# A change to a kernel

A Trainium2 kernel in raw Bass. Each change is traced through the code before it is run; then its result is given, and at the end why.

## The inputs

From the reference program:

~~~python
D_MODEL = 1024
BATCH = 1
SEQ = 256
DEPTH = 2
HEAD_DIM = 64
ATT_HEADS = D_MODEL // 128
ATT_WIDTH = ATT_HEADS * HEAD_DIM
DILATED_CONFIGS = ((128, 1), (512, 4), (2048, 16))
BLOCK = 128
ROPE_THETA = 10000.0
RWKV_HEAD = 64
RWKV_HEADS = D_MODEL // 128
RWKV_WIDTH = RWKV_HEADS * RWKV_HEAD
DECAY_LORA = 64
AAA_LORA = 64
GATE_LORA = 128
RWKV_COLS = 3 * RWKV_WIDTH + DECAY_LORA + AAA_LORA + GATE_LORA
GMLP_CHUNK = 128
GMLP_GROUPS = 8
GMLP_WIDTH = D_MODEL // 2
GMLP_GROUP_DIM = GMLP_WIDTH // GMLP_GROUPS
N_BRANCH = 3
IN_COLS = 3 * ATT_WIDTH + RWKV_COLS + 2 * GMLP_WIDTH + N_BRANCH * D_MODEL
D_FF = 2816
CONV_WIDTH = 3
RMS_EPS = 1e-6
LN_EPS = 1e-5
GN_EPS = 64e-5
NSA_HEADS = 8
NSA_GROUPS = 2
NSA_HPG = NSA_HEADS // NSA_GROUPS
NSA_DH = 64
CMP_BLOCK = 32
CMP_STRIDE = 16
CMP_HIDDEN = 256
SEL_BLOCK = 64
SEL_TOPN = 16
WINDOW = 512
Q_BLOCK = 64
GLA_HEADS = 4
GLA_DK = 128
GLA_DV = 256
GLA_RANK = 16
GLA_TAU = 16.0
GLA_CHUNK = 64
REL_BUCKETS = 32
EPS = 1e-6
def setup_inputs(seed=0):
    out = dict(first_inputs(seed))
    for name, value in second_inputs(seed + 1).items():
        if name != "x":
            out[name + "_2"] = value
    return out
def setup_inputs(seed=0):
    import zlib
    import numpy as np
    out = dict(_drawn_inputs(seed))
    spreads = {}
    factors = {'rwkv_w_up': 5.965,
     'rwkv_a0': 7.378,
     'rwkv_k_k': 4.948,
     'rwkv_k_a': 3.848,
     'rwkv_gn_w': 6.13,
     'rwkv_gn_b': 8.0,
     'gmlp_ln_g': 8.0,
     'gmlp_ln_b': 44.264,
     'gmlp_b_s': 4.614,
     'ffn_conv_b': 6.586,
     'cmp_pos_k_2': 4.334,
     'gla_a_b_2': 2.988}
    for name, (base, spread) in spreads.items():
        noise = np.random.default_rng([zlib.crc32(name.encode()), seed]).standard_normal(out[name].shape)
        drawn = base * np.exp(spread * noise) if base else spread * noise
        out[name] = __import__('jax').numpy.asarray(drawn.astype(out[name].dtype))
    for name, factor in factors.items():
        out[name] = (out[name] * factor).astype(out[name].dtype)
    return out
~~~

## The kernel

This version passes the check below. Parts that the changes do not touch are left out, as marked.

~~~python
from contextlib import ExitStack, contextmanager
import numpy as np
import concourse.bass as bass
from concourse import mybir
ALU = mybir.AluOpType
ACT = mybir.ActivationFunctionType
AX = mybir.AxisListType
F32 = mybir.dt.float32
F32R = mybir.dt.float32r
P = 128
TOK = 256
NT = TOK // P
# ... lines 13 to 17 left out
WIDTH = HEADS * DH
NB = WIDTH // P
D_FF = 2816
NF = D_FF // P
RWKV_COLS = 3 * WIDTH + 64 + 64 + 128
NZ = RWKV_COLS // P
# ... lines 24 to 38 left out
GH, GV = 4, 256
NG = GH * GV // P
CONSTS = ["ident", "blockones", "ones", "strict_up", "incl_up", "strict_lo"] + [f"level{i}" for i in range(6)] + ["lower0", "upper"]
def shape_constants():
# ... lines 43 to 45 left out
    m = {"ident": r == c, "blockones": (r // DH) == (c // DH), "ones": np.ones((P, P), bool),
# ... lines 47 to 72 left out
        self.sem, self.base = sem, 0
    def at(self, n):
        return self.base + n
class Steps(Signal):
# ... lines 77 to 79 left out
    def did(self, ins):
        ins.then_inc(self.sem, 1)
        self.base += 1
        return ins
    def settle(self, eng):
        eng.wait_ge(self.sem, self.moving + self.base)
# ... lines 86 to 91 left out
    steps.moving = it * per
    yield
    assert steps.base - start == per, (steps.base - start, per)
    steps.moving = 0
def repeat(eng, n, unroll, step, peel=0, steps=None, per=0):
# ... lines 97 to 100 left out
    if turns >= 2:
        with eng.Fori(0, turns) as it:
# ... lines 103 to 110 left out
class Program:
# ... lines 112 to 123 left out
    def flag(self, name):
        if name not in self.flags:
            self.flags[name] = Signal(self.sem(name))
        return self.flags[name]
    def all_flags(self):
        return [self.pe_steps, self.act_steps, self.dve_steps, self.pool_steps] + self.slot_landed + list(self.flags.values())
# ... lines 130 to 137 left out
def phase_end(block, k):
    k.phase += 1
    arrived = k.flag("phase_arrived")
    def meet(eng):
        eng.drain().then_inc(arrived.sem, 1)
        eng.wait_ge(arrived.sem, 4 * k.phase)
    @block.tensor
    def _(pe):
        meet(pe)
    @block.scalar
    def _(act):
        meet(act)
    @block.vector
    def _(dve):
        meet(dve)
    @block.gpsimd
    def _(pool):
        meet(pool)
# ... lines 156 to 174 left out
def split_low(eng, k, n, parity):
# ... lines 176 to 178 left out
    eng.wait_ge(k.flag("split_high").sem, n + 1)
    eng.tensor_tensor(k.low[slot][:], k.slots[slot][:], k.high[slot][:].bitcast(F32),
                      ALU.subtract).then_inc(k.flag("split_low").sem, 1)
# ... lines 182 to 190 left out
def bank_wait(eng, k, i, evac):
    for name in ("act_evac", "dve_evac"):
        s = k.flag(name)
        if name in evac:
            v = s.base + i - 1
            if not isinstance(i, int) or v > 0:
                eng.wait_ge(s.sem, v)
        elif isinstance(i, int) and i == 0 and s.base > 0:
            eng.wait_ge(s.sem, s.base)
def product(block, k, kind, width, groups, ktiles=KD, moving=None, stationary=None,
# ... lines 201 to 229 left out
    def program(eng, fn, s, split, st, per_steps):
        def read_out(i, j):
            eng.wait_ge(used.sem, i * per + (first + per))
            fn(i, j, k.pair[(group0 + j) % 2]).then_inc(s.sem, 1)
        def step(i, j):
            for h in range(per):
                if split:
                    split(eng, k, i * per + (first + h + 1), first + j * per + h + 1)
                if fn and h == 0 and j >= 1:
                    read_out(i - 1, j - 1)
        repeat(eng, groups, unroll, step, peel=max(peel, 1), steps=st, per=per_steps)
# ... lines 241 to 244 left out
    def _(eng):
        program(eng, act, k.flag("act_evac"), split_high, None, 0)
    @block.vector
    def _(eng):
        if dve or low == "vector":
            program(eng, dve, k.flag("dve_evac"), split_low if low == "vector" else None, k.dve_steps, dve_per)
    @block.gpsimd
    def _(eng):
        if low == "gpsimd":
            program(eng, None, None, split_low, None, 0)
# ... lines 255 to 258 left out
def ffn_order(pairs, downs):
    out = list(pairs[0])
    for i in range(1, len(pairs)):
        out += list(pairs[i]) + [downs[i - 1]]
    return out + [downs[-1]]
def ffn(block, k, add, conv=None):
# ... lines 265 to 326 left out
    def _(dve):
        def step(i, j):
# ... lines 329 to 332 left out
            if conv:
# ... lines 334 to 339 left out
                for s in (1, 2):
                    k.dve_steps.settle(dve)
# ... lines 342 to 352 left out
            k.dve_steps.settle(dve)
# ... lines 354 to 356 left out
            k.dve_steps.settle(dve)
            v.tensor_tensor(k.hid_low[:, j % 2, :], y, k.hid_high[:, j % 2, :].bitcast(F32), ALU.subtract
# ... lines 359 to 369 left out
def turn(block, k, src, ntiles, dst=None):
# ... lines 371 to 376 left out
    bank = lambda n: k.bank[4 + n][:, :].rearrange("p (b t) -> p b t", b=4)
    @block.tensor
    def _(pe):
        for n, (t, b) in enumerate(batches):
            for i in range(4):
                c = (4 * b + i) * P
                ins = nc.tensor.transpose(k.bank[4 + n][:, i * P:(i + 1) * P], src[:, t, c:c + P], k.c("ident"))
            ins.then_inc(turned.sem, 1)
    @block.scalar
    def _(act):
        for n, (t, b) in enumerate(batches):
            if dst is None:
                act.wait_ge(turned.sem, turned.at(n + 1))
                nc.scalar.copy(part(k.h_high, t, b), bank(n)).then_inc(high.sem, 1)
            elif n % 2 == 0:
                act.wait_ge(turned.sem, turned.at(n + 1))
                nc.scalar.copy(part(dst, t, b), bank(n))
    @block.vector
    def _(dve):
        for n, (t, b) in enumerate(batches):
            if dst is None:
                dve.wait_ge(high.sem, high.at(n + 1))
                nc.vector.tensor_tensor(part(k.h_low, t, b), bank(n), part(k.h_high, t, b).bitcast(F32), ALU.subtract)
            elif n % 2 == 1:
                dve.wait_ge(turned.sem, turned.at(n + 1))
                nc.vector.tensor_copy(part(dst, t, b), bank(n))
    turned.base += len(batches)
    if dst is None:
        high.base += len(batches)
def operand(block, k, src, half, free):
# ... lines 407 to 409 left out
    def _(act):
        act.wait_ge(used.sem, free)
        k.nc.scalar.copy(part(k.h_high), src).then_inc(high.sem, 1)
    @block.vector
    def _(dve):
        dve.wait_ge(high.sem, high.at(1))
        k.nc.vector.tensor_tensor(part(k.h_low), src, part(k.h_high).bitcast(F32), ALU.subtract).then_inc(low.sem, 1)
    @block.tensor
    def _(pe):
        pe.wait_ge(low.sem, low.at(1))
    high.base += 1
    low.base += 1
def rms_norm(block, k, gain, shift=None, eps=RMS_EPS, after=None):
# ... lines 423 to 425 left out
    def _(act):
# ... lines 427 to 430 left out
        nc.scalar.activation(k.stat[:, 4:6], k.stat[:, 2:4], ACT.Sqrt).then_inc(rooted.sem, 1)
# ... lines 432 to 434 left out
    def _(dve):
# ... lines 436 to 438 left out
        k.dve_steps.did(nc.vector.reciprocal(k.stat[:, 6:8], k.stat[:, 4:6]))
        k.dve_steps.settle(dve)
# ... lines 441 to 443 left out
        if shift is not None:
            k.dve_steps.settle(dve)
            for t in range(NT):
                k.dve_steps.did(nc.vector.tensor_tensor(k.xn[:, t, :], k.xn[:, t, :], shift, ALU.add))
# ... lines 448 to 452 left out
        self.tile, self.size, self.at = tile, size, 0
# ... lines 454 to 463 left out
def attention(block, k, qkv, yT):
# ... lines 465 to 472 left out
    S = a.take(HEADS, NT, TOK)
# ... lines 474 to 479 left out
    def rotate(op, steps, eng, t):
        src = qkv[:, t, 0:2 * WIDTH].rearrange("p (h x d) -> p x h d", h=16, x=2)
        dst = rot[:, t, :].rearrange("p (h x d) -> p x h d", h=16, x=2)
        cos = k.cos[:, t, :].unsqueeze(1).to_broadcast([P, 16, 32])
        sin = k.sin[:, t, :].unsqueeze(1).to_broadcast([P, 16, 32])
        for x, second in ((0, ALU.subtract), (1, ALU.add)):
            steps.did(op(part[:, t, 0], src[:, x], cos, ALU.mult))
            steps.did(op(part[:, t, 1], src[:, 1 - x], sin, ALU.mult))
            steps.settle(eng)
            steps.did(op(dst[:, x], part[:, t, 0], part[:, t, 1], second))
            steps.settle(eng)
    @block.vector
    def _(dve):
        rotate(nc.vector.tensor_tensor, k.dve_steps, dve, 0)
    @block.gpsimd
    def _(pool):
        rotate(nc.gpsimd.tensor_tensor, k.pool_steps, pool, 1)
# ... lines 497 to 508 left out
    def out(act, b):
        act.wait_ge(mixed.sem, mixed.at(2 * b + 2))
        nc.scalar.copy(yT[:, b, :], k.bank[4 + b % 2][:, 0:TOK]).then_inc(yread.sem, 1)
    @block.tensor
    def _(pe):
# ... lines 514 to 519 left out
        for h in range(HEADS):
# ... lines 521 to 523 left out
            for i, (t, s) in enumerate(((0, 0), (1, 0), (1, 1))):
                ins = nc.tensor.transpose(k.bank[6 + h % 2][:, i * P:(i + 1) * P], S[:, h, t, s * P:(s + 1) * P],
                                          k.c("ident"))
# ... lines 527 to 531 left out
    def _(dve):
# ... lines 533 to 551 left out
        k.dve_steps.settle(dve)
        nc.vector.reciprocal(rec[:, 0:16], tot[:, 0:16]).then_inc(rec_ready.sem, 1)
# ... lines 554 to 564 left out
    def _(act):
# ... lines 566 to 572 left out
                n = (t + 1) * P
                ins = nc.scalar.activation(S[:, h, t, 0:n], S[:, h, t, 0:n], ACT.Copy,
                                           scale=rec[:, 2 * h + t:2 * h + t + 1])
            ins.then_inc(scaled[0].sem, 1)
        for h in range(0, HEADS, 2):
            act.wait_ge(pturned.sem, pturned.at(h + 1))
            nc.scalar.copy(PT[:, h, :], k.bank[6 + h % 2][:, 0:384]).then_inc(pread[0].sem, 1)
            if h >= 2:
                out(act, h // 2 - 1)
        out(act, NB - 1)
    for s, n in ((scored, 16), (took, 16), (maxed, 16), (powered, 16), (rec_ready, 1), (scaled[0], 4), (scaled[1], 4),
                 (pturned, 8), (pread[0], 4), (pread[1], 4), (mixed, 8), (yread, 4)):
# ... lines 585 to 591 stand in the diff
    def _(pe):
        for t in range(NT):
            for b in range(NB):
                ins = nc.tensor.transpose(k.bank[4 + t][:, b * P:(b + 1) * P], src[:, b, t * P:(t + 1) * P], k.c("ident"))
            ins.then_inc(turned.sem, 1)
    @block.scalar
    def _(act):
        for t in range(NT):
            act.wait_ge(turned.sem, turned.at(t + 1))
            nc.scalar.copy(dst[:, t, :], k.bank[4 + t][:, :]).then_inc(read.sem, 1)
    turned.base += NT
    read.base += NT
    phase_end(block, k)
def delta_rule(block, k, AR, BT, KT, Btok, Ktok, Vtok, S, W, U, ends, y):
    nc, v, big = k.nc, k.nc.vector, k.big
    steps = k.dve_steps
    LEVELS = range(1, 6)
    wide8 = lambda x: x.rearrange("p (h t) -> p h t", h=HEADS)
    L, AK, RB, RK, Z, X, T = (k.arena.tile[:, k.gram_at + n * D:k.gram_at + (n + 1) * D] for n in range(7))
    AV = k.xn[:, 0, 0:WIDTH]
    over = lambda m, n=HEADS: k.c(m).unsqueeze(1).to_broadcast([P, n, P])
    head = lambda h: slice(64 * (h % 2), 64 * (h % 2) + 64)
    hp = lambda h: slice(((h % 2) * NB + h // 2) * P, ((h % 2) * NB + h // 2 + 1) * P)
    hv = lambda h: slice(h * DH, (h + 1) * DH)
    side = lambda x: slice(x * 512, (x + 1) * 512)
    heads = lambda x: range(x, HEADS, 2)
    grams, masked = k.flag("grams_done"), k.flag("grams_masked")
    lz, t_ready, second, z_added = (k.flag(n) for n in ("lz_done", "t_ready", "z_products", "z_added"))
# ... lines 620 to 627 left out
    def _(pe):
        for t in range(NT):
            tt = slice(t * P, (t + 1) * P)
            A_ = lambda h: AR[head(h), h // 2, 0, tt]
            R_ = lambda h: AR[head(h), h // 2, 1, tt]
            B_ = lambda h: BT[head(h), h // 2, tt]
            K_ = lambda h: KT[head(h), h // 2, tt]
# ... lines 635 to 648 left out
            for n, level in enumerate(LEVELS):
# ... lines 650 to 665 left out
                if level == 5:
                    for h in range(HEADS):
                        ins = nc_matmul(k, k.bank[7][:, hv(h)], AK[:, hp(h)], Vtok[:, t, hv(h)], True, True)
                    ins.then_inc(av.sem, 1)
            pe.wait_ge(z_added.sem, z_added.at(t * 10 + 10))
            for c in chunks(t):
# ... lines 672 to 674 left out
                for h in range(HEADS):
                    ins = nc_matmul(k, k.bank[h % 2][rows, (h // 2) * DH:(h // 2 + 1) * DH],
                                    AR[head(h), h // 2, 0, tokens(c)], now[head(h), h // 2, :], True, True)
                ins.then_inc(as_done.sem, 1)
                for h in range(HEADS):
                    ins = nc_matmul(k, k.bank[5][head(h), (h // 2) * 64:(h // 2) * 64 + 64], Ktok[rows, t, hv(h)],
                                    Vtok[rows, t, hv(h)], True, True)
# ... lines 682 to 689 left out
                for h in range(HEADS):
                    ins = nc_matmul(k, k.bank[6][head(h), (h // 2) * 64:(h // 2) * 64 + 64], now[head(h), h // 2, :],
                                    AR[head(h), h // 2, 1, tokens(c)], True, True)
                ins.then_inc(rs_done.sem, 1)
                pe.wait_ge(u_ready.sem, u_ready.at(c + 1))
                for h in range(HEADS):
                    ins = nc_matmul(k, k.bank[4][head(h), (h // 2) * 64:(h // 2) * 64 + 64], Btok[rows, t, hv(h)],
                                    U[rows, hv(h)], True, True)
                ins.then_inc(bu_done.sem, 1)
            for h in range(HEADS):
                o = k.bank[7][head(h), (h // 2) * P:(h // 2 + 1) * P]
                nc_matmul(k, o, U[:, hv(h)], RB[:, hp(h)], True, False)
                ins = nc_matmul(k, o, Vtok[:, t, hv(h)], RK[:, hp(h)], False, True)
            ins.then_inc(inner_done.sem, 1)
    @block.vector
    def _(dve):
        for t in range(NT):
# ... lines 707 to 711 left out
            steps.settle(dve)
            v.tensor_tensor(wide8(Z), wide8(Z), over("ident"), ALU.add)
            v.tensor_tensor(wide8(X), wide8(X), over("ident"), ALU.add).then_inc(masked.sem, 1)
            for n, dst, m in ((3, AK, "strict_up"), (4, RB, "incl_up")):
                dve.wait_ge(grams.sem, grams.at(5 * t + n))
                v.tensor_tensor(wide8(dst), wide8(big[n - 1]), over(m), ALU.mult)
# ... lines 718 to 732 left out
            for c in chunks(t):
# ... lines 734 to 743 left out
                steps.settle(dve)
# ... lines 745 to 748 left out
                steps.settle(dve)
# ... lines 750 to 753 left out
            yt = flat4(y)[:, :, t * P:(t + 1) * P]
            dve.wait_ge(rs_read.sem, rs_read.at(2 * t + 2))
            dve.wait_ge(inner_done.sem, inner_done.at(t + 1))
            v.tensor_tensor(yt, yt, flat4(k.bank[7]), ALU.add).then_inc(inner_read.sem, 1)
    @block.scalar
    def _(act):
        for t in range(NT):
            act.wait_ge(av.sem, av.at(t + 1))
            nc.scalar.copy(AV, k.bank[7]).then_inc(av_read.sem, 1)
            for c in chunks(t):
                act.wait_ge(rs_done.sem, rs_done.at(c + 1))
                nc.scalar.copy(flat4(y)[:, :, tokens(c)], k.bank[6][:, 0:256].rearrange("p (b t) -> p b t", b=NB)
# ... lines 766 to 769 left out
        s.base += NT * n
def rwkv(block, k, zT, wide, scratch, keep, yT):
    nc, v = k.nc, k.nc.vector
    steps = k.dve_steps
    AR, BT, KT, g, bonus, Btok, Ktok, Vtok, y, S, W, U, ends = keep
    T2, T3, T4, small = scratch
    T0, T1, T5 = (flat4(x) for x in (k.xn[:, 0, :], k.xn[:, 1, :], y))
    T2, T3, T4 = flat4(T2), flat4(T3), flat4(T4)
    T0f = k.xn[:, 0, :]
    diff = k.arena.tile[:, k.tok_at:k.tok_at + NZ * TOK].rearrange("p (b t) -> p b t", t=TOK)
    R, K, V = zT[:, 0:4, :], zT[:, 4:8, :], zT[:, 8:12, :]
    th, sgx = small[:, 0:TOK], small[:, TOK:2 * TOK]
    lora, g_up = wide[:, 0:WIDTH], wide[:, WIDTH:2 * WIDTH]
# ... lines 783 to 809 stand in the diff
            nc_matmul(k, o, k.c("ones")[0:1, :], k.w0[0:1, :], False, True)
# ... lines 811 to 816 stand in the diff
        nc.scalar.activation(T0f, big[0], ACT.Sigmoid)
        for b in range(NB):
            nc.scalar.activation(T1[:, b, :], four(1)[:, b, :], ACT.Sigmoid, bias=blk("a0", b))
    @block.vector
    def _(dve):
        v.tensor_copy(g, big[2])
        for b in range(NB):
            steps.did(v.tensor_scalar(T5[:, b, :], K[:, b, :], blk("k_k", b), None, ALU.mult))
    phase_end(block, k)
    @block.tensor
    def _(pe):
        for n, m in ((0, "incl_up"), (1, "strict_up")):
            for b in range(NB):
                for t in range(NT):
                    nc_matmul(k, four(n)[:, b, t * P:(t + 1) * P], T0f[:, t * WIDTH + b * P:t * WIDTH + (b + 1) * P],
                              k.c(m), True, True)
    @block.vector
    def _(dve):
        v.tensor_tensor(diff[:, 0:4, :], T5, T5, ALU.mult)
        for b in range(NB):
            steps.did(v.tensor_scalar(diff[:, 4 + b, :], T1[:, b, :], -1.0, blk("k_a", b), ALU.add, ALU.mult))
        steps.settle(dve)
        v.scalar_tensor_tensor(K, diff[:, 4:8, :], 1.0, K, ALU.add, ALU.mult)
    phase_end(block, k)
    @block.tensor
    def _(pe):
        for half in range(2):
            nc_matmul(k, big[2][:, half * 512:(half + 1) * 512], k.c("blockones"),
                      diff[:, 2 * half:2 * half + 2, :].rearrange("p b t -> p (b t)"), True, True)
    @block.scalar
    def _(act):
        nc.scalar.activation(T2, four(0), ACT.Exp, scale=-DECAY)
        nc.scalar.activation(T3, four(0), ACT.Exp, scale=DECAY)
        nc.scalar.activation(T4, four(1), ACT.Exp, scale=-DECAY)
    @block.vector
    def _(dve):
        steps.did(v.tensor_tensor(T0, R, K, ALU.mult))
        steps.settle(dve)
        for b in range(NB):
            v.tensor_scalar(T0[:, b, :], T0[:, b, :], blk("r_k", b), None, ALU.mult)
    phase_end(block, k)
    @block.tensor
    def _(pe):
        for half in range(2):
            nc_matmul(k, big[3][:, half * 512:(half + 1) * 512], k.c("blockones"), T0f[:, half * 512:(half + 1) * 512],
                      True, True)
    @block.scalar
    def _(act):
        nc.scalar.activation(diff[:, 4:8, :], four(2), ACT.Sqrt)
    @block.gpsimd
    def _(pool):
        nc.gpsimd.tensor_copy(ends, T2[:, :, CHUNK - 1:TOK:CHUNK])
# ... lines 869 to 893 stand in the diff
    def head_sum(x):
        @block.tensor
        def _(pe):
            for half in range(2):
                nc_matmul(k, big[0][:, half * 512:(half + 1) * 512], k.c("blockones"), x[:, half * 512:(half + 1) * 512],
                          True, True)
        phase_end(block, k)
    head_sum(y)
    @block.vector
    def _(dve):
        steps.did(v.scalar_tensor_tensor(y, big[0], -1.0 / DH, y, ALU.mult, ALU.add))
        steps.settle(dve)
        v.tensor_tensor(T0f, y, y, ALU.mult)
# ... lines 907 to 909 left out
    def _(dve):
        v.tensor_scalar(T0f, big[0], 1.0 / DH, GN_EPS, ALU.mult, ALU.add)
    phase_end(block, k)
    @block.scalar
    def _(act):
        nc.scalar.activation(T0f, T0f, ACT.Sqrt)
    phase_end(block, k)
    @block.vector
    def _(dve):
        steps.did(v.reciprocal(T0f, T0f))
        steps.settle(dve)
        steps.did(v.tensor_tensor(y, y, T0f, ALU.mult))
        steps.settle(dve)
        for b in range(NB):
            steps.did(v.tensor_scalar(flat4(y)[:, b, :], flat4(y)[:, b, :], blk("gn_w", b), blk("gn_b", b), ALU.mult, ALU.add))
        steps.settle(dve)
        steps.did(v.tensor_tensor(y, y, bonus, ALU.add))
        steps.settle(dve)
        v.tensor_tensor(yT, flat4(y), flat4(g), ALU.mult)
    phase_end(block, k)
def flat4(x):
    return x.rearrange("p (b t) -> p b t", b=NB)
def gmlp(block, k, uv, w_s, yT):
    nc, v = k.nc, k.nc.vector
    steps = k.dve_steps
# ... lines 935 to 937 left out
    def _(pool):
        nc.gpsimd.tensor_tensor(w_s.rearrange("p (g i) -> p g i", g=HEADS), w_s.rearrange("p (g i) -> p g i", g=HEADS),
                                k.c("upper").unsqueeze(1).to_broadcast([P, HEADS, P]), ALU.mult)
    @block.vector
    def _(dve):
        for t in range(NT):
            steps.did(v.tensor_reduce(k.stat[:, t:t + 1], vv(t), AX.X, ALU.add))
        steps.settle(dve)
        steps.did(v.tensor_scalar(k.stat[:, 2:4], k.stat[:, 0:2], -1.0 / WIDTH, None, ALU.mult))
        steps.settle(dve)
# ... lines 948 to 951 left out
    def _(act):
        for t in range(NT):
            nc.scalar.activation(k.xn[:, t, 0:WIDTH], vv(t), ACT.Square, accum_out=k.stat[:, t:t + 1])
    phase_end(block, k)
    @block.vector
    def _(dve):
        v.tensor_scalar(k.stat[:, 2:4], k.stat[:, 0:2], 1.0 / WIDTH, LN_EPS, ALU.mult, ALU.add)
    phase_end(block, k)
    @block.scalar
    def _(act):
        nc.scalar.activation(k.stat[:, 4:6], k.stat[:, 2:4], ACT.Sqrt)
    phase_end(block, k)
    @block.vector
    def _(dve):
        steps.did(v.reciprocal(k.stat[:, 6:8], k.stat[:, 4:6]))
        steps.settle(dve)
        for t in range(NT):
            steps.did(v.scalar_tensor_tensor(vv(t), vv(t), k.stat[:, 6 + t:7 + t], ln_g, ALU.mult, ALU.mult))
        steps.settle(dve)
# ... lines 971 to 974 left out
    def _(pe):
        for t in range(NT):
            for g in range(HEADS):
                nc_matmul(k, k.bank[4 + t][:, g * 64:(g + 1) * 64], w_s[:, g * P:(g + 1) * P],
                          uv[:, t, WIDTH + g * 64:WIDTH + (g + 1) * 64], True, True)
    phase_end(block, k)
    @block.vector
    def _(dve):
        for t in range(NT):
            for g in range(HEADS):
                u = uv[:, t, g * 64:(g + 1) * 64]
                v.scalar_tensor_tensor(u, k.bank[4 + t][:, g * 64:(g + 1) * 64], k.col["b_s"][:, g:g + 1], u, ALU.add,
# ... lines 987 to 990 left out
def chunk_arrays():
# ... lines 992 to 998 left out
    def ffn(a, g, d):
        return ffn_order(list(zip(channel(a), channel(g))), [tiles(d[r:r + 2 * P]) for r in range(0, D_FF, 2 * P)])
# ... lines 1001 to 1008 left out
FIRST_COLS = {"c": KD, "mu": NZ, "a0": NB, "k_k": NB, "k_a": NB, "r_k": NB, "gn_w": NB, "gn_b": NB,
              "conv_w": 3 * NF, "conv_b": NF, "b_s": HEADS}
FIRST_WIDE = {"lora": WIDTH, "g_up": WIDTH, "w_s": HEADS * P}
def first_small(v, l):
    col = lambda a: a.reshape(-1, P).T
    cols = [col(v["c"][0]), col(v["rwkv_mu"][l]), col(v["rwkv_a0"][l]), col(v["rwkv_k_k"][l]), col(v["rwkv_k_a"][l]),
            col(v["rwkv_r_k"][l].reshape(-1)), col(v["rwkv_gn_w"][l]), col(v["rwkv_gn_b"][l]),
            col(v["ffn_conv_w"][l].reshape(-1)), col(v["ffn_conv_b"][l]), v["gmlp_b_s"][l].T]
# ... lines 1017 to 1022 left out
    out, at = {}, 0
# ... lines 1024 to 1027 left out
def modulation(block, k, weights, cact, rowb, ring, sums):
# ... lines 1029 to 1034 left out
    def _(sp):
        for n in range(groups * KD):
            if n >= ADA_SLOTS:
                sp.wait_ge(used.sem, n + 1 - ADA_SLOTS)
            sp.dma_start(ring[n % ADA_SLOTS], weights[n]).then_inc(landed[n % ADA_SLOTS].sem, 16)
    @block.vector
    def _(dve):
        dve.wait_ge(c_ready.sem, c_ready.at(1))
        for n in range(groups * KD):
# ... lines 1044 to 1046 left out
            if kt == 0:
# ... lines 1048 to 1053 left out
                k.dve_steps.settle(dve)
# ... lines 1055 to 1070 left out
    def copy_out(act, g):
        act.wait_ge(summed.sem, first_sum + g + 1)
        for half in range(2):
            at = g * SLOT + half * D
            ins = nc.scalar.copy(mod_flat(k)[:, at:at + D], both(g)[half])
        ins.then_inc(copied.sem, 1)
    @block.scalar
    def _(act):
        for g in range(groups - 1):
            copy_out(act, g)
    @block.vector
    def _(dve):
        dve.wait_ge(copied.sem, copied.at(1))
# ... lines 1084 to 1090 left out
def first_layer(block, k, A, l):
    nc = k.nc
    a = k.arena
    a.at = 0
# ... lines 1095 to 1105 left out
    def _(act):
        act.dma_start(k.cols1[:], row("cols1").rearrange("a p n -> (a p) n")).then_inc(k.flag("cols_landed").sem, 16)
        for dst, src in ((rowb[0:1, :], row("rows1")[:, 0:6 * D]), (k.w0[0:1, :], row("rows1")[:, 6 * D:6 * D + WIDTH]),
                         (spread, row("spread1")[:, 0:2 * D].partition_broadcast(P).rearrange("p a n -> p (a n)"))):
            act.dma_start(dst, src).then_inc(small.sem, 16)
        act.wait_ge(k.flag("cols_landed").sem, 16)
        nc.scalar.activation(cact, k.col["c"], ACT.Silu).then_inc(k.flag("c_ready").sem, 1)
# ... lines 1113 to 1116 left out
    def scale_gain(scale, n):
        @block.vector
        def _(dve):
            k.dve_steps.did(nc.vector.scalar_tensor_tensor(mod[:, scale, :], mod[:, scale, :], 1.0,
                                                           spread[:, n * D:(n + 1) * D], ALU.add, ALU.mult))
            k.dve_steps.settle(dve)
# ... lines 1123 to 1126 left out
    def _(act):
        split_high(act, k, 0, 0)
    @block.vector
    def _(dve):
        split_low(dve, k, 0, 0)
    turn(block, k, k.xn, KD)
    phase_end(block, k)
    a.at = body
    att = a.take(NT, 3 * WIDTH)
    product(block, k, "token", 512, 3, stationary=tok,
            act=lambda i, j, ps: nc.scalar.copy(att[:, 0, i * 512:(i + 1) * 512], ps[:, 0, :]),
# ... lines 1138 to 1141 left out
    a.at = body
    AR = mod[:, 0:2, :].rearrange("p m n -> p (m n)").rearrange("p (b x t) -> p b x t", b=NB, x=2)
    BT, KT = a.take(NB, TOK), a.take(NB, TOK)
    g, bonus = (yT[:, n * NB:(n + 1) * NB, :].rearrange("p b t -> p (b t)") for n in (2, 1))
    k.tok_at = a.at
    Btok, Ktok, Vtok = (a.take(NT, WIDTH) for _ in range(3))
# ... lines 1148 to 1150 left out
    zT = a.take(NZ, TOK)
# ... lines 1152 to 1155 left out
    def _(act):
        act.dma_start(lora, row("wide1")[:, :, 0:2 * WIDTH].rearrange("a p n -> (a p) n")).then_inc(small.sem, 16)
    small.base += 16
    zcopy = lambda f: lambda i, j, ps: f(zT[:, 2 * i:2 * i + 2, :].rearrange("p b t -> p (b t)"), ps[:, 0, :])
    product(block, k, "channel", 256, NZ // 2, moving=k.h_parts, unroll=8, act=zcopy(nc.scalar.copy))
    @block.tensor
    def _(pe):
        pe.wait_ge(small.sem, small.base)
    phase_end(block, k)
    rwkv(block, k, zT, lora, scratch, (AR, BT, KT, g, bonus, Btok, Ktok, Vtok, y, S, W, U, ends), yT[:, NB:2 * NB, :])
    a.at = body
# ... lines 1167 to 1169 left out
    def _(act):
        act.dma_start(k.ln, row("spread1")[:, 2 * D:2 * D + 2 * WIDTH].partition_broadcast(P).rearrange("p a n -> p (a n)")
                      ).then_inc(small.sem, 16)
        act.dma_start(w_s, row("wide1")[:, :, 2 * WIDTH:].rearrange("a p n -> (a p) n")).then_inc(small.sem, 16)
        act.wait_ge(small.sem, small.base + 32)
# ... lines 1175 to 1180 left out
    a.at = body
    gates = a.take(NT, 3 * D)
    product(block, k, "token", 512, 6, stationary=tok, act=both(lambda o, i: nc.scalar.activation(o, i, ACT.Sigmoid), gates))
# ... lines 1184 to 1194 left out
    def merge(op, steps, eng, t):
        for n in (1, 2):
            steps.did(op(gates[:, t, 0:D], gates[:, t, 0:D], gates[:, t, n * D:(n + 1) * D], ALU.add))
            steps.settle(eng)
    @block.vector
    def _(dve):
        merge(nc.vector.tensor_tensor, k.dve_steps, dve, 0)
    @block.gpsimd
    def _(pool):
        merge(nc.gpsimd.tensor_tensor, k.pool_steps, pool, 1)
# ... lines 1205 to 1212 left out
    a.at = body
    k.ffn_act, k.ffn_conv = a.take(2, 512), a.take(2, 512)
    ffn(block, k, lambda dve, half, ps: gated_add(k, half, ps, mod[:, 5, :]),
        conv=(k.col["conv_w"].rearrange("p (j b) -> p j b", j=3), k.col["conv_b"]))
    phase_end(block, k)
def gated_add(k, i, ps, gate):
# ... lines 1219 to 1221 left out
    k.dve_steps.settle(k.nc.vector)
    for t in range(NT):
        ins = k.nc.vector.tensor_tensor(k.x[:, t, cols], k.x[:, t, cols], k.xn[:, t, cols], ALU.add)
# ... lines 1225 to 1249 left out
    a.at = 0
# ... lines 1251 to 1253 left out
    def _(dve):
        dve.wait_ge(loaded.sem, 32)
        for h in range(HEADS):
            v.tensor_scalar(cols[0:32, h, :], k.c("ones")[0:32, :], table[0:32, h:h + 1], None, ALU.mult)
        v.memset(line[:, :, TOK:512], NEG)
    phase_end(block, k)
    @block.tensor
    def _(pe):
        for h in range(HEADS):
            nc_matmul(k, k.bank[h][:, 0:TOK], cols[0:32, h, :], onehot[0:32, :], True, True)
    phase_end(block, k)
    @block.vector
    def _(dve):
        for h in range(HEADS):
            v.tensor_copy(line[:, h, 0:TOK], k.bank[h][:, 0:TOK])
# ... lines 1269 to 1278 left out
    k.arena.at = 0
# ... lines 1280 to 1288 left out
def compress(block, k, pairs, keysT, values):
# ... lines 1290 to 1310 left out
    def _(act):
        nc.scalar.copy(parts[0], whole)
    phase_end(block, k)
    @block.vector
    def _(dve):
        v.tensor_tensor(parts[1], whole, parts[0].bitcast(F32), ALU.subtract)
# ... lines 1317 to 1329 left out
    def _(act):
        for c in range(first + 1, first + 5):
            split_high(act, k, c, c)
    @block.vector
    def _(dve):
        for c in range(first + 1, first + 5):
            split_low(dve, k, c, c)
# ... lines 1337 to 1339 left out
    def _(act):
        for n in range(2):
            nc.scalar.activation(hid_tok[0:2 * NC, n, :], k.bank[4 + n][0:2 * NC, 0:2 * P], ACT.Silu)
    phase_end(block, k)
    @block.tensor
    def _(pe):
        for n in range(2):
            for hb in range(2):
                at = (2 * n + hb) * 2 * NC
                nc.tensor.transpose(k.bank[7][:, at:at + 2 * NC], hid_tok[0:2 * NC, n, hb * P:(hb + 1) * P],
                                    k.c("ident")[0:2 * NC, 0:2 * NC])
    phase_end(block, k)
    @block.vector
    def _(dve):
        v.tensor_copy(hid.rearrange("p n b c -> p (n b c)"), k.bank[7][:, 0:8 * NC])
# ... lines 1355 to 1365 left out
    def _(dve):
        for half in range(2):
            v.tensor_copy(keysT[half * 64:half * 64 + 64, 0:2 * NC], k.bank[4][0:64, 0:2 * NC])
        v.tensor_copy(values[0:NC, :], k.bank[5][0:NC, 0:2 * DH])
    phase_end(block, k)
    a.at = mark
def nsa(block, k, qT, keysT, valuesT, kc, vc, gates, oT):
# ... lines 1373 to 1375 left out
    S = a.take(HEADS, NT, 2 * TOK)
# ... lines 1377 to 1424 left out
    def _(dve):
        k.dve_steps.did(v.reciprocal(k.rec[:, 0:48], k.tot[:, 0:48]))
        k.dve_steps.settle(dve)
        v.tensor_tensor(k.rec[:, 0:48], k.rec[:, 0:48], gates, ALU.mult)
# ... lines 1429 to 1432 left out
    base = lambda h: 4 * (h % 2)
# ... lines 1434 to 1446 left out
    def _(pe):
        for h in range(HEADS):
# ... lines 1449 to 1453 left out
            for n in range(2):
                for i, (t, s) in enumerate(((0, 0), (1, 0), (1, 1))):
                    nc.tensor.transpose(k.bank[base(h) + n][:, i * P:(i + 1) * P],
                                        S[:, h, t, n * TOK + s * P:n * TOK + (s + 1) * P], k.c("ident"))
            for t in range(NT):
                ins = nc.tensor.transpose(k.bank[base(h) + 2][0:NC, t * P:(t + 1) * P], C[:, h, t, 0:NC], k.c("ident"))
# ... lines 1460 to 1463 left out
    def out(act, b):
        act.wait_ge(mixed.sem, mixed.at(2 * b + 2))
        nc.scalar.copy(oT[:, b, :], k.bank[3 + 4 * (b % 2)][:, 0:TOK]).then_inc(yread.sem, 1)
    @block.scalar
    def _(act):
# ... lines 1469 to 1473 left out
        for h in range(HEADS):
# ... lines 1475 to 1479 left out
            nc.scalar.copy(PT[:, h % 2, 0, :], k.bank[base(h)][:, 0:384]).then_inc(pread[0].sem, 1)
# ... lines 1481 to 1503 left out
    a.at = mark
def gla(block, k, qT, kT, vb, rb, alT, gain, oT):
    nc, v = k.nc, k.nc.vector
    steps = k.dve_steps
# ... lines 1508 to 1512 left out
    qd, ks = a.take(GH, TOK), a.take(GH, TOK)
    kst, AT = a.take(NT, WIDTH), a.take(NT * GH, P)
# ... lines 1515 to 1518 left out
    def _(pe):
        for t in range(NT):
            d = big[0][:, t * WIDTH:(t + 1) * WIDTH]
            nc_matmul(k, d, alT[0:16, t * P:(t + 1) * P], k.a_w2[0:16, :], True, False)
            nc_matmul(k, d, k.c("ones")[0:1, :], k.w0[0:1, :], False, True)
    phase_end(block, k)
    @block.scalar
    def _(act):
        k.act_steps.did(nc.scalar.activation(ex, big[0], ACT.Abs))
        k.act_steps.settle(act)
        k.act_steps.did(nc.scalar.activation(ex, ex, ACT.Exp, scale=-1.0))
        k.act_steps.settle(act)
        nc.scalar.activation(ex, ex, ACT.Ln, bias=1.0)
    phase_end(block, k)
    @block.vector
    def _(dve):
        v.scalar_tensor_tensor(la, big[0], 0.0, ex, ALU.min, ALU.subtract)
    phase_end(block, k)
    @block.tensor
    def _(pe):
        for h in range(GH):
            for t in range(NT):
                nc_matmul(k, flat4(big[0])[:, h, t * P:(t + 1) * P], la[:, t * WIDTH + h * P:t * WIDTH + (h + 1) * P],
                          k.c("incl_up"), True, True)
    phase_end(block, k)
    @block.vector
    def _(dve):
        v.tensor_copy(B, flat4(big[0]))
    phase_end(block, k)
    @block.vector
    def _(dve):
        last = chunks(B)[:, :, :, CHUNK - 1:CHUNK]
        for h in range(GH):
            v.tensor_tensor(chunks(ks)[:, h], last[:, h].to_broadcast([P, NCH, CHUNK]), chunks(B)[:, h], ALU.subtract)
    @block.scalar
    def _(act):
        nc.scalar.activation(qd, flat4(big[0]), ACT.Exp, scale=1.0 / 16)
        nc.scalar.activation(ki, flat4(big[0]), ACT.Exp, scale=-1.0 / 16)
        nc.scalar.activation(ends, B[:, :, CHUNK - 1:TOK:CHUNK], ACT.Exp, scale=1.0 / 16)
    phase_end(block, k)
    @block.scalar
    def _(act):
        nc.scalar.activation(ks, ks, ACT.Exp, scale=1.0 / 16)
    @block.vector
    def _(dve):
        v.tensor_tensor(qd, qd, qT, ALU.mult)
        v.tensor_tensor(ki, ki, kT, ALU.mult)
    phase_end(block, k)
    @block.vector
    def _(dve):
        v.tensor_tensor(ks, ks, kT, ALU.mult)
        v.memset(S[:, 0], 0.0)
    @block.tensor
    def _(pe):
        for n in range(NT * GH):
            h, t = n % GH, slice((n // GH) * P, (n // GH + 1) * P)
            nc_matmul(k, big[1][:, n * P:(n + 1) * P], ki[:, h, t], qd[:, h, t], True, True)
    phase_end(block, k)
    @block.vector
# ... lines 1578 to 1584 stand in the diff
        now, nxt = S[:, c % 2], S[:, (c + 1) % 2]
        @block.tensor
        def _(pe):
            for h in range(GH):
                vv = vb[:, t, h * GV:(h + 1) * GV]
                d = big[0][rows, h * GV:(h + 1) * GV]
                nc_matmul(k, d, qd[:, h, cc], now[:, h, :], True, False)
                nc_matmul(k, d, AT[:, t * GH + h, p0:p0 + 64], vv, False, True)
                nc_matmul(k, big[1][:, h * GV:(h + 1) * GV], kst[rows, t, h * P:(h + 1) * P], vv[rows], True, True)
        phase_end(block, k)
        @block.vector
        def _(dve):
            for h in range(GH):
                v.scalar_tensor_tensor(nxt[:, h, :], now[:, h, :], ends[:, h, c:c + 1],
                                       big[1][:, h * GV:(h + 1) * GV], ALU.mult, ALU.add)
        @block.scalar
        def _(act):
            nc.scalar.copy(o[rows, t, :], big[0][rows, :])
# ... lines 1603 to 1605 left out
    def _(act):
        for t in range(NT):
            for h in range(GH):
                nc.scalar.activation(k.xn[:, t, h * GV:(h + 1) * GV], o[:, t, h * GV:(h + 1) * GV], ACT.Square,
                                     accum_out=ss[:, t * GH + h:t * GH + h + 1])
    phase_end(block, k)
    @block.vector
    def _(dve):
        v.tensor_scalar(k.tot[:, 0:8], ss, 1.0 / GV, RMS_EPS, ALU.mult, ALU.add)
    phase_end(block, k)
    @block.scalar
    def _(act):
        nc.scalar.activation(k.rec[:, 0:8], k.tot[:, 0:8], ACT.Sqrt)
    phase_end(block, k)
    @block.vector
    def _(dve):
        steps.did(v.reciprocal(ss, k.rec[:, 0:8]))
        steps.settle(dve)
# ... lines 1624 to 1628 left out
        steps.settle(dve)
# ... lines 1630 to 1634 left out
    a.at = mark
def second_layer(block, k, A, l):
    nc = k.nc
    a = k.arena
    a.at = HEADS * NT * TOK
# ... lines 1640 to 1650 left out
    def _(act):
        spread = row("spread2").partition_broadcast(P).rearrange("p a n -> p (a n)")
        act.dma_start(k.spread[:], spread[:, 0:D]).then_inc(gain_landed.sem, 16)
        for dst, src in ((cols, row("cols2").rearrange("a p n -> (a p) n")),
                         (k.a_w2[0:16, :], row("a_w2").rearrange("a p n -> (a p) n")), (k.w0[0:1, :], row("rows2")),
                         (out_norm, spread[:, 3 * D:4 * D])):
            act.dma_start(dst, src).then_inc(small.sem, 16)
# ... lines 1658 to 1660 left out
        def _(dve):
            dve.wait_ge(gain_landed.sem, 16 * (n + 1))
# ... lines 1663 to 1665 left out
            def _(act):
                act.dma_start(k.spread[:], row("spread2")[:, (n + 1) * D:(n + 2) * D].partition_broadcast(P).rearrange(
                    "p a n -> p (a n)")).then_inc(gain_landed.sem, 16)
    def feed_forward(n):
        a.at = body
# ... lines 1671 to 1673 left out
            def _(act):
                split_high(act, k, 0, 0)
            @block.vector
            def _(dve):
                split_low(dve, k, 0, 0)
# ... lines 1679 to 1684 left out
    a.at = body
# ... lines 1686 to 1692 left out
    def _(act):
        act.wait_ge(small.sem, small.at(0))
        nc.scalar.copy(small_high, w_small)
    norm(1)
    @block.vector
    def _(dve):
        nc.vector.tensor_tensor(small_low, w_small, small_high.bitcast(F32), ALU.subtract)
# ... lines 1700 to 1708 left out
    def split_pairs(i, j, ps):
        for n in range(2):
            for g in range(2):
                for par in range(2):
                    ins = nc.scalar.copy(pairs[par * 64:par * 64 + 64, n, g, :],
# ... lines 1714 to 1716 left out
    def both_halves(dst):
        def out(i, j, ps):
            for g in range(2):
                for half in range(2):
                    ins = nc.scalar.copy(dst[half * 64:half * 64 + 64, g, :], ps[g * 64:g * 64 + 64, 0, 0:TOK])
# ... lines 1722 to 1727 left out
    def _(pe):
        for kt in range(KD):
            ins = split_product(k, k.bank[4][0:SMALL, 0:TOK], (small_high[:, kt, :], small_low[:, kt, :]), k.h_parts(kt),
                                kt == 0, kt == KD - 1)
    phase_end(block, k)
    @block.tensor
    def _(pe):
        for n in range(2):
            for t in range(NT):
                nc.tensor.transpose(k.bank[5][:, (2 * n + t) * P:(2 * n + t + 1) * P], valuesT[:, n, t * P:(t + 1) * P],
                                    k.c("ident"))
    @block.scalar
    def _(act):
        nc.scalar.activation(gatesT[GATE_AT:SMALL, :], k.bank[4][GATE_AT:SMALL, 0:TOK], ACT.Sigmoid)
        nc.scalar.copy(alT[0:16, :], k.bank[4][0:16, 0:TOK])
    phase_end(block, k)
    @block.tensor
    def _(pe):
        for t in range(NT):
            nc_matmul(k, k.bank[6][:, t * 24:(t + 1) * 24], gatesT[GATE_AT:SMALL, t * P:(t + 1) * P],
                      k.c("ident")[GATE_AT:SMALL, GATE_AT:SMALL], True, True)
    @block.scalar
    def _(act):
        nc.scalar.copy(values.rearrange("p n t d -> p (n t d)"), k.bank[5])
    phase_end(block, k)
    @block.scalar
    def _(act):
        nc.scalar.copy(gates, k.bank[6][:, 0:48])
    compress(block, k, pairs, kc, vc)
    nsa(block, k, qT, [keys[:, 0], keys[:, 1]], [values[:, 0], values[:, 1]], kc, vc, gates, oT)
    a.at = mixers
    qb, kb, vb, rb = a.take(GH, TOK), a.take(GH, TOK), a.take(NT, GH * GV), a.take(NT, GH * GV)
    for dst, scale in ((qb, P ** -0.5), (kb, 1.0)):
        product(block, k, "channel", 256, 2, moving=k.h_parts, unroll=4,
                act=lambda i, j, ps, dst=dst, scale=scale: nc.scalar.activation(
                    flat(dst[:, 2 * i:2 * i + 2, :]), ps[:, 0, :], ACT.Copy, scale=scale))
    token_out = lambda op, dst: (lambda i, j, ps: [op(dst[:, t, i * 512:(i + 1) * 512], ps[:, t, :]) for t in range(NT)][-1])
# ... lines 1765 to 1769 left out
    a.at = mixers
    gm = a.take(NT, 2 * D)
    product(block, k, "token", 512, 4, stationary=tok,
            act=token_out_dyn(lambda o, i: nc.scalar.activation(o, i, ACT.Sigmoid), gm))
# ... lines 1774 to 1783 left out
    def _(dve):
        nc.vector.tensor_tensor(gm[:, 0, 0:D], gm[:, 0, 0:D], gm[:, 0, D:2 * D], ALU.add)
    @block.gpsimd
    def _(pool):
        nc.gpsimd.tensor_tensor(gm[:, 1, 0:D], gm[:, 1, 0:D], gm[:, 1, D:2 * D], ALU.add)
# ... lines 1789 to 1795 left out
def token_out_dyn(op, dst):
    def out(i, j, ps):
        for t in range(NT):
            ins = op(dst[:, t, bass.ds(i * 512, 512)], ps[:, t, :])
# ... lines 1800 to 1804 left out
        ins = k.nc.vector.scalar_tensor_tensor(k.x[:, t, cols], ps[:, t, :], factor, k.x[:, t, cols], ALU.mult, ALU.add)
    return ins
def build(nc, A, O, dump=None):
    with ExitStack() as ctx:
# ... lines 1809 to 1823 left out
        k.col = columns(k.cols1, FIRST_COLS)
# ... lines 1825 to 1830 left out
        k.bank = [banks[i // 2][:, i % 2, :] for i in range(8)]
# ... lines 1832 to 1836 left out
            def _(sp):
                sp.dma_start(square[:], A["c_square"]).then_inc(loaded, 16)
                sp.dma_start(rows[:], A["c_rows"]).then_inc(loaded, 16)
                sp.dma_start(k.x[:], A["x"].rearrange("a (t p) n -> p (a t) n", p=P)).then_inc(loaded, 16)
            @block.vector
            def _(dve):
                dve.wait_ge(loaded, 48)
# ... lines 1844 to 1852 left out
            def _(sp):
                sp.dma_start(k.spread[:, 0:D], A[name].partition_broadcast(P).rearrange("p a n -> p (a n)")
                             ).then_inc(small.sem, 16)
            @block.vector
            def _(dve):
                dve.wait_ge(small.sem, 16)
# ... lines 1859 to 1864 left out
            def _(dve):
                nc.vector.tensor_copy(k.x[:], k.xn[:])
# ... lines 1867 to 1876 left out
            def _(sp):
                sp.wait_ge(k.flag("phase_arrived").sem, 4 * k.phase)
                sp.dma_start(O["out"].rearrange("a (t p) n -> p (a t) n", p=P), k.xn[:]).then_inc(stored, 16)
                sp.wait_ge(stored, 16)
# ... lines 1881 to 1907 left out
~~~

## The check

Each version is built for the chip and then run in the instruction-level simulator with its race detector on. The run must end, and the outputs must be finite and agree with the reference within bounds. A version can fail by a data race, a semaphore race, a deadlock, NaN or inf, wrong values, a read of memory that it has not written, or a refusal by the build. The simulator fills memory that was never written with NaN and refuses most reads of bytes that still belong to an earlier tile.

## Change 1, to the kernel above

~~~diff
--- before.py
+++ after.py
@@ -585,7 +585,7 @@
         s.base += n
     phase_end(block, k)
     a.at = mark
-def turn_back(block, k, src, dst):
+def turn_back(block, k, src, dst, bank):
     turned, read = k.flag("turned"), k.flag("turn_read0")
     nc = k.nc
     @block.tensor
@@ -783,27 +783,37 @@
     big = k.big
     four = lambda i: flat4(big[i])
     blk = lambda name, b: k.col[name][:, b:b + 1]
+    diffed, shifted, lora_in = k.flag("token_diffs"), k.flag("shifted"), k.flag("lora_inputs")
+    def differences(eng, lo, hi):
+        eng.tensor_tensor(diff[:, lo:hi, 1:TOK], zT[:, lo:hi, 0:TOK - 1], zT[:, lo:hi, 1:TOK], ALU.subtract)
+        return eng.tensor_scalar(diff[:, lo:hi, 0:1], zT[:, lo:hi, 0:1], -1.0, None, ALU.mult)
+    def shift(b):
+        return v.scalar_tensor_tensor(zT[:, b, :], diff[:, b, :], k.col["mu"][:, b:b + 1], zT[:, b, :], ALU.mult, ALU.add)
     @block.gpsimd
     def _(pool):
-        nc.gpsimd.tensor_tensor(diff[:, 0:7, 1:TOK], zT[:, 0:7, 0:TOK - 1], zT[:, 0:7, 1:TOK], ALU.subtract)
-        nc.gpsimd.tensor_scalar(diff[:, 0:7, 0:1], zT[:, 0:7, 0:1], -1.0, None, ALU.mult)
-    @block.vector
-    def _(dve):
-        v.tensor_tensor(diff[:, 7:NZ, 1:TOK], zT[:, 7:NZ, 0:TOK - 1], zT[:, 7:NZ, 1:TOK], ALU.subtract)
-        v.tensor_scalar(diff[:, 7:NZ, 0:1], zT[:, 7:NZ, 0:1], -1.0, None, ALU.mult)
-    phase_end(block, k)
-    @block.vector
-    def _(dve):
-        for b in list(range(12, NZ)) + list(range(12)):
-            v.scalar_tensor_tensor(zT[:, b, :], diff[:, b, :], k.col["mu"][:, b:b + 1], zT[:, b, :], ALU.mult, ALU.add)
-    phase_end(block, k)
-    @block.scalar
-    def _(act):
+        differences(nc.gpsimd, 0, 5).then_inc(diffed.sem, 1)
+    @block.vector
+    def _(dve):
+        steps.did(differences(v, 12, NZ))
+        steps.settle(dve)
+        for b in range(12, NZ):
+            ins = shift(b)
+        ins.then_inc(shifted.sem, 1)
+        steps.did(differences(v, 5, 12))
+        steps.settle(dve)
+        for b in range(5, 12):
+            shift(b)
+        dve.wait_ge(diffed.sem, diffed.at(1))
+        for b in range(5):
+            shift(b)
+    @block.scalar
+    def _(act):
+        act.wait_ge(shifted.sem, shifted.at(1))
         nc.scalar.activation(th[0:64, :], zT[0:64, 12, :], ACT.Tanh)
-        nc.scalar.activation(sgx, zT[:, 13, :], ACT.Sigmoid)
-    phase_end(block, k)
-    @block.tensor
-    def _(pe):
+        nc.scalar.activation(sgx, zT[:, 13, :], ACT.Sigmoid).then_inc(lora_in.sem, 1)
+    @block.tensor
+    def _(pe):
+        pe.wait_ge(lora_in.sem, lora_in.at(1))
         for t in range(NT):
             o = big[0][:, t * WIDTH:(t + 1) * WIDTH]
             nc_matmul(k, o, th[0:64, t * P:(t + 1) * P], lora[0:64, :], True, False)
@@ -811,6 +821,8 @@
         for b in range(NB):
             nc_matmul(k, big[1][:, b * TOK:(b + 1) * TOK], lora[64:P, b * P:(b + 1) * P], zT[64:P, 12, :], True, True)
             nc_matmul(k, big[2][:, b * TOK:(b + 1) * TOK], g_up[:, b * P:(b + 1) * P], sgx, True, True)
+    for s in (diffed, shifted, lora_in):
+        s.base += 1
     phase_end(block, k)
     @block.scalar
     def _(act):
@@ -869,25 +881,28 @@
         nc.gpsimd.tensor_tensor(AR[:, :, 1, :], R, T2, ALU.mult)
         nc.gpsimd.tensor_tensor(KT, K, T3, ALU.mult)
     phase_end(block, k)
-    @block.vector
-    def _(dve):
-        v.tensor_tensor(flat4(bonus), four(3), V, ALU.mult)
+    b_ready = k.flag("b_ready")
+    turn_back(block, k, V, Vtok, 4)
+    turn_back(block, k, KT, Ktok, 0)
+    @block.vector
+    def _(dve):
         steps.did(v.tensor_scalar(diff[:, 4:8, :], diff[:, 4:8, :], 1e-12, None, ALU.max))
         steps.settle(dve)
         steps.did(v.reciprocal(diff[:, 4:8, :], diff[:, 4:8, :]))
         steps.settle(dve)
         steps.did(v.tensor_tensor(T5, T5, diff[:, 4:8, :], ALU.mult))
         steps.settle(dve)
-        v.scalar_tensor_tensor(AR[:, :, 0, :], T5, -1.0, T4, ALU.mult, ALU.mult)
         steps.did(v.tensor_tensor(T1, T5, T1, ALU.mult))
         steps.settle(dve)
-        v.tensor_tensor(BT, T1, T3, ALU.mult)
-    phase_end(block, k)
-    for src, dst in ((BT, Btok), (KT, Ktok), (V, Vtok)):
-        turn_back(block, k, src, dst)
-    @block.vector
-    def _(dve):
+        v.tensor_tensor(BT, T1, T3, ALU.mult).then_inc(b_ready.sem, 1)
+        v.scalar_tensor_tensor(AR[:, :, 0, :], T5, -1.0, T4, ALU.mult, ALU.mult)
+        v.tensor_tensor(flat4(bonus), four(3), V, ALU.mult)
         v.memset(S[:, 0], 0.0)
+    @block.tensor
+    def _(pe):
+        pe.wait_ge(b_ready.sem, b_ready.at(1))
+    turn_back(block, k, BT, Btok, 2)
+    b_ready.base += 1
     phase_end(block, k)
     delta_rule(block, k, AR, BT, KT, Btok, Ktok, Vtok, S, W, U, ends, y)
     phase_end(block, k)
@@ -1578,7 +1593,8 @@
     def _(dve):
         v.tensor_tensor(AT, big[1].rearrange("p (n t) -> p n t", t=P),
                         k.c("incl_up").unsqueeze(1).to_broadcast([P, NT * GH, P]), ALU.mult)
-    turn_back(block, k, ks, kst)
+    turn_back(block, k, ks, kst, 4)
+    phase_end(block, k)
     for c in range(NCH):
         t, p0 = c // 2, 64 * (c % 2)
         rows, cc = slice(p0, p0 + 64), slice(c * CHUNK, (c + 1) * CHUNK)
~~~

### Trace

1. The hunks, in order.
 - (a) `turn_back` gains a parameter `bank`. Its semaphores are `turned` and `turn_read0`.
 - (b) The token shift in `rwkv` loses three phase ends. Flags `token_diffs`, `shifted` and `lora_inputs` replace them. It touches `diff`, `zT`, `th`, `sgx` and `big[0..2]`.
 - (c) The V and KT turns move ahead of the vector phase. The BT turn follows behind the flag `b_ready`, and the vector operations are reordered. It touches `diff[:, 4:8]`, `T5`, `T1`, `BT`, `AR`, `bonus`, `S`, `Vtok`, `Ktok` and `Btok`.
 - (d) `gla` calls `turn_back(block, k, ks, kst, 4)` and adds `phase_end`.

2. Hunk (a): does the body use `bank`? The hunk is 585,7 to 585,7, and the next is 783 to 783, so no line between them moves. The body still writes `k.bank[4 + t][:, b * P:(b + 1) * P]`, still copies with `nc.scalar.copy(dst[:, t, :], k.bank[4 + t][:, :])`, and still ends with `phase_end(block, k)`. The parameter is unused, so every call uses banks 4 and 5 and ends in a barrier. All four calls pass the new argument: three in `rwkv` and one in `gla`. That is legal Python. The unused argument alone breaks nothing.

3. Hunk (b), differences. Pool writes `diff[:, 0:5]` from `zT` blocks 0 to 4 and increments `diffed` on its last instruction. DVE first does blocks 12 and 13, settles, shifts them, does blocks 5 to 11, settles, shifts those, then waits `diffed.at(1)`, which is base+1, before shifting 0 to 4. The TOK step stays inside a block, so the slices are disjoint by block. Could a shift overwrite a `zT` block that Pool still reads? Pool reads only blocks 0 to 4, and those are shifted after `dve.wait_ge(diffed.sem, diffed.at(1))`. On Pool each core serves its own 16 partitions in queue order, and both instructions cover all 128 partitions, so the counted second one follows the first core by core. The operands are SBUF only, legal for GpSimd.

4. The lora chain. ACT waits `shifted`, incremented on block 13's shift, which sits behind block 12's in the same DVE FIFO. PE waits `lora_in` before reading `th`, `sgx` and `zT[64:P, 12, :]`. The last is ordered through ACT's own wait on `shifted`. PE writes `big[0..2]`; the product before it ended with a barrier. Each flag is raised once and its base rises by 1, so the counts agree. Could `th` or `sgx` overlap `diff`, which is now alive when ACT writes them? The allocation of `small` is left out, so this stays open and carries no weight.

5. Hunk (c), PSUM first. With WIDTH 512, `big[n]` appears to span banks 2n and 2n+1. `four(2)` is then banks 4 and 5, and `four(3)` banks 6 and 7. Does a turn into banks 4 and 5 destroy something still needed? `four(2)` was read by `nc.scalar.activation(diff[:, 4:8, :], four(2), ACT.Sqrt)`, and the printed `phase_end(block, k)` ahead of the turns closes that. The later `bonus` reads `four(3)`, which the turns do not touch. No collision arises between DVE on 6/7 and PE on 4/5.

6. Now the SBUF destinations. `k.tok_at = a.at` is followed directly by `Btok, Ktok, Vtok = (a.take(NT, WIDTH) for _ in range(3))`. Each take is 2 × 512 = 1024 elements per partition:
 - Btok at tok_at + 0 to 1024
 - Ktok at 1024 to 2048
 - Vtok at 2048 to 3072

 `diff` is `k.arena.tile[:, k.tok_at:k.tok_at + NZ * TOK]`, or 14 × 256 = 3584 elements from the same start. Block b sits at 256b, so `diff[:, 4:8, :]` is 1024 to 2048, exactly Ktok. `diff[:, 0:4]` is Btok and `diff[:, 8:12]` is Vtok.

7. Is any of these blocks alive when its turn writes it?
 - Vtok: blocks 8 to 11 held only token differences, consumed by the shift. Dead, so this is fine.
 - Btok: blocks 0 to 3 held `T5` squared, consumed by the blockones matmul into `big[2]`. Dead.
 - Ktok: blocks 4 to 7 hold the square root of the summed squares, the norm of `kk`. The first reader is now `v.tensor_scalar(diff[:, 4:8, :], diff[:, 4:8, :], 1e-12, None, ALU.max)`, which stands after `turn_back(block, k, KT, Ktok, 0)`.

 In the version before, all three turns came after that block. Now the ACT copy replaces the norm with transposed KT before it is read. The barrier in `turn_back` orders write and read, so no race detector objects. The bytes were written, through one arena tile, so an unwritten-memory report does not fit either.

8. What follows numerically? The max with 1e-12 and the reciprocal act on transposed KT, which has both signs. Every negative entry becomes 1e-12, then 1e12. That is roughly half of them, supposing signs are mixed. `T5` is multiplied by this, so about half its entries grow by 1e12. `AR[:, :, 0]` is `-T5 * T4` and `BT` is `T5 * T1 * T3`, each carrying that factor. The same DVE operations also overwrite Ktok in place with the reciprocals, so Ktok holds values up to 1e12 in place of K.

9. Do these stay finite? In `delta_rule` the Gram of AR with BT sums over 64 channels. Channels with both entries inflated give terms of order 1e24 times ordinary factors, and decay between neighbouring tokens is mild. The gram tiles then go through `LEVELS = range(1, 6)`, with products of `L`, `Z` and `X`. The lines of those products are mostly left out, but the names and level masks show a triangular inverse built from products. Even two factors of 1e22 give 1e44, above the float32 limit of about 3.4e38. A level therefore overflows to inf, and a later mask multiply of inf by 0, or inf minus inf, gives NaN. Even apart from this, `BT` is turned into Btok and enters the state update each chunk, compounding 1e12 factors with the 1e12 entries of Ktok across chunks.

10. The rest of (c). PE waits `b_ready.at(1)`, incremented on the BT write, before the BT turn; the base then rises by 1. The AR, bonus and S writes after the increment are closed by `phase_end`. Moving AR behind the T1 product changes nothing, since `T5` and `T4` are not altered between. Hunk (d): two consecutive `phase_end` calls each raise `k.phase`, with four arrivals for each, so no hang follows.

11. Weighing. The overwrite of `diff[:, 4:8]` by Ktok happens on every schedule and is ordered, so neither a race nor a hang is expected from it. The result is certainly wrong. Magnitudes of 1e12 squared, multiplied again in the inverse, make overflow to inf and then NaN the likely first symptom, with finite wrong values second. The open question on `small` could only add a race.

Verdict before the run: it produces NaN or inf (chance of passing: 3 in 100).

### Result

The version produced NaN or inf.

~~~text
NonfiniteError: pair1 has 7928 nonfinite elements, 12.09716796875%
~~~

## Trying a fix

Step 7 found it: the KT turn fills `Ktok`, which is `diff[:, 4:8, :]`, before the max and reciprocal read the norm. The 7928 nonfinite elements are 12.097% of 65536, one [128, 512] array; `pair1` is likely a PSUM bank pair that step 9's overflow reached.

~~~diff
--- before.py
+++ after.py
@@ -884,5 +884,4 @@
     b_ready = k.flag("b_ready")
     turn_back(block, k, V, Vtok, 4)
-    turn_back(block, k, KT, Ktok, 0)
     @block.vector
     def _(dve):
@@ -903,4 +902,5 @@
         pe.wait_ge(b_ready.sem, b_ready.at(1))
     turn_back(block, k, BT, Btok, 2)
+    turn_back(block, k, KT, Ktok, 0)
     b_ready.base += 1
     phase_end(block, k)
~~~

The norm now survives until `T5` has used it, and the phase end inside the BT turn orders that use before `Ktok` is written. The early V turn and `b_ready` stay. The BT turn fills only `diff[:, 0:4, :]` and banks 4 and 5, while `bonus` reads 6 and 7. Flag counts are unchanged. The left-out placement of `small` and `S` is the remaining risk, a modest one. Chance of passing: 90 in 100.

The patched version passed the check.

The run confirms that holding the KT turn back removes the nonfinite values; the patched version was not run on a chip. It cures the fault. It gives up the early KT turn, which now also follows the BT turn, more order than the norm's last read needs.

The cause reads 65536 as "one [128, 512] array": the message's figures give only that count, so shape and bank pair are guesses. `bank` remains unused, untested alone.

## Why change 1 failed

The deciding rule is from the code: a value must be read for the last time before its bytes are reused. Before change 1 all three turns stood behind the phase end of the vector block that read the norms, and that order protected them.

The overwrite is fully ordered, so a chip would compute the same wrong factors (not run).

The trace in hindsight. The forecast of the trace was right. Steps 6 and 7 decided it, and both hold.

Step 9 rested partly on left-out lines: the route to overflow through the levels is a guess, and the message does not settle it.

The doubt in step 4 about `small` is settled for the simulator: the patched version keeps those lines and passes. Step 2's unused `bank` was harmless, as each turn still ended in `phase_end`; the patched version keeps that too.

To carry over. When a change moves a write into a buffer ahead of other work, work out the offsets of every view cut from the same arena, and check that the last read of each overlapping view still comes first; barriers order such an overwrite without making it right.
